# A change to a kernel

A Trainium2 kernel in raw Bass. Each change is traced through the code before it is run; then its result is given, and at the end why.

## The inputs

From the reference program:

~~~python
D_MODEL = 1024
BATCH = 1
SEQ = 128
DEPTH = 2
DEC_BATCH = 1
DEC_SEQ = 512
PAST_LEN = 128
GRID_W = 64
POS_BASE = 10000.0
N_EVEN = (DEPTH + 1) // 2
N_ODD = DEPTH // 2
N_DIR = 2
A_HEADS = 12
A_HEAD_DIM = 64
D_A = A_HEADS * A_HEAD_DIM
DECAY_LORA = 64
AAA_LORA = 64
GATE_LORA = 128
B_GROUPS = 4
B_GROUP_DIM = 64
D_B = B_GROUPS * B_GROUP_DIM
D_C = 512
CONV_WIDTH = 31
D_HEADS = 4
D_HEAD_DIM = 128
D_D = D_HEADS * D_HEAD_DIM
CHUNK = 128
N_EXPERTS = 16
D_EXPERT = 1024
EC_FACTOR = 2
RMS_EPS = 1e-6
LN_EPS = 1e-5
GN_EPS = 64e-5
kernel_name = 'hybrid_rwkv7_fnet_conformer_gmlp_ec_moe_diffusion_step'
~~~

The reference program's inputs, by name, type and shape:

~~~text
x_prompt: float32 [1, 128, 1024]
x_sample: float32 [1, 512, 1024]
state_wkv: float32 [1, 1, 2, 12, 64, 64]
c: float32 [1, 1024]
c_ctx: float32 [1024]
mod_w: float32 [2, 1024, 6144]
mod_b: float32 [2, 6144]
norm_mix: float32 [2, 1024]
norm_ffn: float32 [2, 1024]
final_norm: float32 [1024]
ev_w_in: float32 [1, 1024, 2560]
ev_w_out: float32 [1, 1024, 1024]
ev_mu_rkv: float32 [1, 3, 768]
ev_mu_wag: float32 [1, 3, 1024]
ev_w0: float32 [1, 2, 768]
ev_w1: float32 [1, 2, 1024, 64]
ev_w2: float32 [1, 2, 64, 768]
ev_a0: float32 [1, 2, 768]
ev_a1: float32 [1, 2, 1024, 64]
ev_a2: float32 [1, 2, 64, 768]
ev_g1: float32 [1, 1024, 128]
ev_g2: float32 [1, 128, 768]
ev_k_k: float32 [1, 768]
ev_k_a: float32 [1, 768]
ev_r_k: float32 [1, 12, 64]
ev_gn_w: float32 [1, 768]
ev_gn_b: float32 [1, 768]
od_w_in: float32 [1, 1024, 2048]
od_w_out: float32 [1, 1024, 1024]
od_conv_w: float32 [1, 31, 512]
od_conv_b: float32 [1, 512]
od_cln_g: float32 [1, 512]
od_cln_b: float32 [1, 512]
od_vln_g: float32 [1, 512]
od_vln_b: float32 [1, 512]
od_w_s: float32 [1, 4, 128, 128]
od_b_s: float32 [1, 4, 128]
moe_router: float32 [2, 1024, 16]
moe_router_b: float32 [2, 16]
moe_w_gate: float32 [2, 16, 1024, 1024]
moe_w_up: float32 [2, 16, 1024, 1024]
moe_w_down: float32 [2, 16, 1024, 1024]
~~~

## The kernel

This version passes the check below. Parts that the changes do not touch are left out, as marked.

~~~python
from contextlib import ExitStack, contextmanager
import numpy as np
import concourse.bass as bass
from concourse import mybir
ALU = mybir.AluOpType
ACT = mybir.ActivationFunctionType
AX = mybir.AxisListType
F32 = mybir.dt.float32
F32R = mybir.dt.float32r
U8 = mybir.dt.uint8
U32 = mybir.dt.uint32
P = 128
# ... lines 13 to 15 left out
T = NS + NP
# ... lines 17 to 19 left out
HP = 6
# ... lines 21 to 49 left out
def build(nc, t):
    ctx = ExitStack()
    with ctx:
        def sb(name, shape, dt=F32):
            return ctx.enter_context(nc.sbuf_tensor(name, shape, dt))
        lasting, passing = {}, {}
        scope = []
        def sem(name):
            if name.startswith(("slab", "act_done", "dve_done", "pool_done", "sp_done", "pe_done", "swdma")):
                if name not in lasting:
                    lasting[name] = ctx.enter_context(nc.semaphore(name))
                return lasting[name]
            if name not in passing:
                passing[name] = scope[-1].enter_context(nc.semaphore(name))
            return passing[name]
# ... lines 65 to 85 left out
        ps = ctx.enter_context(nc.psum_tensor("ps", [P, 8, 512], F32))
        psf = ps[:, :, :].rearrange("p b n -> p (b n)")
        def pair(q):
            return psf[:, q * 1024:q * 1024 + T]
# ... lines 90 to 109 left out
        def routing_scratch():
            flat = work["lora"][:, :, :].rearrange("p s n -> p (s n)")
# ... lines 112 to 117 left out
        def fold_router(dve, l):
            wr, br, parts, shifted = routing_scratch()
            wg, mean = routing_weights()
# ... lines 121 to 124 left out
            for r in range(2):
                dve.tensor_tensor(wg[:, :, r, 0:E], wr, bcast(gain[:, 2 * l + 1, :, r], 2, E), ALU.mult).then_inc(dve_done, 1)
# ... lines 127 to 131 left out
            pe.matmul(ps[:, 7, 256:256 + 2 * E], ones[:, :], routing_scratch()[3].rearrange("p r e -> p (r e)"), start=True, stop=True).then_inc(sem("bias_summed"), 1)
# ... lines 133 to 135 left out
            dve.wait_ge(sem("bias_summed"), 1).then_inc(sem("bias_summed"), -1)
# ... lines 137 to 151 left out
        def sum_and_route_first(pe):
            wg, mean = routing_weights()
# ... lines 154 to 159 left out
            for r, a, b in SEGS:
                for i in range(4):
                    route_add(pe, i, wg[:, i, r], x[:, i], (a, b), stop=i == 3 and r == 1)
        def sum_and_route_next(pe):
            wg, mean = routing_weights()
# ... lines 165 to 168 left out
            for r, a, b in SEGS:
                for i in range(3):
                    route_add(pe, i, wg[:, 4 + i, r], x[:, 4 + i], (a, b), stop=(i, r) not in ((0, 0), (1, 1), (2, 1)))
        def sum_and_route_last(pe):
            wg, mean = routing_weights()
            pe.wait_ge(sem("xsq_ready"), 1).then_inc(sem("xsq_ready"), -1)
            route_add(pe, 0, wg[:, 7, 0], x[:, 7], (0, NS), stop=True)
            route_add(pe, 3, mean, h[:, 3], (0, NS), stop=True)
            route_add(pe, 1, wg[:, 7, 1], x[:, 7], (NS, T), stop=True)
# ... lines 178 to 183 left out
        def copy_sums(act, q=3):
            act.wait_ge(sem("xsums_ready"), 1).then_inc(sem("xsums_ready"), -1)
            act.activation(h[:, 4], pair(q), ACT.Copy).then_inc(sem("xsums_copied"), 1)
# ... lines 187 to 191 left out
        def keep_busy(pe, bank, n):
            for _ in range(n):
                pe.matmul(ps[:, bank, 0:P], ident, ident, start=True, stop=True)
# ... lines 195 to 217 left out
        act_done, dve_done, pool_done, sp_done = (sem(e + "_done") for e in ("act", "dve", "pool", "sp"))
        @contextmanager
        def mixer_memory(layer):
            with ExitStack() as mem:
                mix = mem.enter_context(nc.sbuf_tensor(f"mix_{layer}", [P, KC, T], F32))
                lora = mem.enter_context(nc.sbuf_tensor(f"lora_{layer}", [P, 3, T], F32))
# ... lines 224 to 226 left out
                area = mem.enter_context(nc.sbuf_tensor(f"wk_{layer}", [P, size], F32))
                work.update(area=area, size=size, mix=mix, lora=lora, tables=tables, m8=m8)
# ... lines 229 to 237 left out
        def expert_memory(layer):
            with ExitStack() as mem:
                def tile(name, shape, dt=F32):
                    work[name] = mem.enter_context(nc.sbuf_tensor(f"{name}_{layer}", shape, dt))
# ... lines 242 to 284 left out
        def norm(l, n, prefetch=None):
            with stage() as block:
# ... lines 287 to 293 left out
                def _(pe):
                    keep_busy(pe, 0, 5)
# ... lines 296 to 352 left out
        def mod_turn(pe, parts, bank=6):
# ... lines 354 to 358 left out
        def copy_rows(act):
            act.wait_ge(sem("rows_ready"), 1).then_inc(sem("rows_ready"), -1)
            act.activation(mod_rows(), psf[:, 6 * 512:8 * 512], ACT.Copy).then_inc(sem("rows_copied"), 1)
        def take_mods(dve, a, b, bank=6):
# ... lines 363 to 376 left out
        def opening():
            mix, lora = work["mix"], work["lora"]
# ... lines 379 to 388 left out
            xm = (lora, cv(3, T))
# ... lines 390 to 396 left out
            with stage() as block:
# ... lines 398 to 511 left out
                def _(act):
# ... lines 513 to 530 left out
                    for m in range(2):
                        act.activation(ufeat[:, m], pair(1 + m), ACT.Copy).then_inc(act_done, 1)
                    act.wait_ge(act_done, 2).then_inc(act_done, -2)
                    act.sem_inc(sem("u_sbuf"), 1)
                    for tt in range(NT):
                        act.wait_ge(sem("utok_ready"), 1).then_inc(sem("utok_ready"), -1)
                        act.activation(utok[:, tt].rearrange("p m k n -> p (m k n)"), ps[:, tt % 2], ACT.Copy).then_inc(sem("utok_copied"), 1)
                    for m in range(2):
                        act.wait_ge(sem("fourier_ready"), 1).then_inc(sem("fourier_ready"), -1)
                        act.activation(mix[:, HP + m], pair(1 + m), ACT.Copy).then_inc(sem("fourier_read"), 1)
                    for s in range(3):
                        act.wait_ge(sem("lora_ready"), 1).then_inc(sem("lora_ready"), -1)
                        act.activation(lora[:, s], pair(s), ACT.Copy if s == 1 else ACT.Tanh, scale=(1.0, 1.0, 0.5)[s]).then_inc(act_done, 1)
                        done(*(("half_sigmoid",) if s == 2 else ()))
                @block.vector
                def _(dve):
                    def done(n=1):
                        dve.wait_ge(dve_done, n).then_inc(dve_done, -n)
                    def prompt(c):
                        dve.wait_ge(sem("scaled_d"), 1).then_inc(sem("scaled_d"), -1)
                        dve.tensor_scalar(h[:, c, NS:T], h[:, c, NS:T], gain[:, 0, c, 1:2], mod[:, 0, 0, c, 1:2], ALU.mult, ALU.add).then_inc(dve_done, 1)
                        done()
                        dve.sem_inc(sem("h_prompt"), 1)
                    def mixed(c):
                        d, hc = dh[:, c % 2], h[:, c]
                        dve.wait_ge(sem("h_mixed"), 1).then_inc(sem("h_mixed"), -1)
                        dve.tensor_tensor(d[:, 1:T - 1], hc[:, 0:T - 2], hc[:, 2:T], ALU.add).then_inc(dve_done, 1)
                        done()
                        dve.tensor_copy(d[:, 0:NS + 1:NS], hc[:, 1:NS + 2:NS]).then_inc(dve_done, 1)
                        dve.tensor_copy(d[:, NS - 1:T:NP], hc[:, NS - 2:T - 1:NP]).then_inc(dve_done, 1)
                        done(2)
                        dve.scalar_tensor_tensor(d, d, 0.5, hc, ALU.mult, ALU.subtract).then_inc(dve_done, 1)
                        done()
                        if c >= 2:
                            dve.wait_ge(sem("xm_used"), 1).then_inc(sem("xm_used"), -1)
                        mu = V("mu_wag").rearrange("p (s c) -> p s c", s=3)
                        for s in range(3):
                            dve.scalar_tensor_tensor(xm[c % 2][:, s], d, mu[:, s, c:c + 1], hc, ALU.mult, ALU.add).then_inc(sem("xm_ready"), 1)
                    dve.memset(mod_wide(), 0.0).then_inc(dve_done, 1)
                    done()
                    dve.wait_ge(sem("th"), 1).then_inc(sem("th"), -1)
                    cond = V("cond").rearrange("p (c r) -> p c r", r=2)
                    dve.scalar_tensor_tensor(th, th, 1.0, cond, ALU.add, ALU.mult).then_inc(dve_done, 1)
                    done()
                    dve.tensor_scalar(mod_wide()[:, :, 30:32], th, 0.5, None, ALU.mult).then_inc(dve_done, 1)
                    done()
                    dve.sem_inc(sem("scond"), 1)
                    token_rates(dve)
                    take_mods(dve, 0, EARLY)
                    take_gain(dve, 0, 0)
                    dve.wait_ge(sem("spread"), 1).then_inc(sem("spread"), -1)
                    for c in range(KC):
                        dve.tensor_tensor(h[:, c, 0:NS], x[:, c, 0:NS], pair(0)[:, 0:NS], ALU.mult).then_inc(sem("scaled"), 1)
                        dve.tensor_tensor(h[:, c, NS:T], x[:, c, NS:T], pair(0)[:, NS:T], ALU.mult).then_inc(sem("scaled_d"), 1)
                        if c:
                            prompt(c - 1)
                    prompt(KC - 1)
                    for c in range(KC):
                        mixed(c)
                    dve.wait_ge(sem("half_sigmoid"), 1).then_inc(sem("half_sigmoid"), -1)
                    dve.tensor_scalar(lora[:, 2], lora[:, 2], 0.5, 0.5, ALU.mult, ALU.add).then_inc(dve_done, 1)
                    done()
        def out_weights():
            late = Carve()(3, KC, 256)
# ... lines 595 to 601 stand in the diff
                mm = pe.matmul(pair(OUT_AT[m])[:, a:b], out_weights()[m // 2][:, c, m % 2 * P:(m % 2 + 1) * P], mix[:, (c + 1) % HP if c < HP else c, a:b], start=first, stop=last)
            return mm
        EARLY_OUT = [c for c in range(KC) if c != HP - 1]
        def even_heads():
            mix, lora, wk = work["mix"], work["lora"], work["area"]
            ca = Carve()
            mat = ca(NT, 2, 2, 4, P)
            xx = ca(NT, 2, 2, 2, HD)
            yw = ca(NT, 2, 2, HD)
            us = Carve(ca.at - NT * 4 * HD)(2, NT, P)
            assert ca.at == PAIR0[0]
            win = ca(KC, 3, P)
            w2 = ca(2, P)
            wg = ca(P)
            hpv = ca(NHPV)
            hv = ca(NHPV + 13)
            warm = ca(1)
            gnv = ca(2)
            ar = ca(2, NT, 2, P)
            nb = ca(2, NT, P)
            kp = ca(2, NT, P)
            tokm = ca(NT, 4, P)
            vtok = ca(NT, P)
            s0 = ca(2, NT, P)
            rs = ca(4, P)
            bon = ca(T)
            lw0 = ca(T)
            rel = ca(2, NT, P + 1)
            eP = ca(2, NT, P + 1)
            eN = rel
            ec = ca(2, NT)
            ctr = ca(NT)
            stin = ca(2, HD)
            sout = ca(2, HD)
            stmp = ca(2, P)
            ecc = ca(2, NT)
            proj, shf, rkv, kk = x[:, 0:2], x[:, 2:4], x[:, 4:7], x[:, 7]
            lw = (lw0, kk)
            icl = (proj[:, 0], shf[:, 0])
            ysb, yc, ysq, root, gate = proj[:, 1], proj[:, 0], lw0, rkv[:, 1], shf[:, 1]
            place = (1, 0, 0)
            HALF_MU, HALF_W0, HALF_A0, HALF_KA, ONE_MU, ONE_KA = 12, 15, 17, 20, 21, 24
            headones = C("headones")
            eye64 = C("eye64")
            tri = C("tri").rearrange("p (z n) -> p z n", z=2)
            lv = work["m8"]
            invT = lambda g, z, hh, lo, hi: xx[lo:hi, g, z, 0, hh]
# ... lines 649 to 668 left out
            with stage() as block:
                @block.sync
                def _(sp):
# ... lines 672 to 680 left out
                    def load_gate(i):
                        sp.dma_start(wg, w2v[bass.ds(i, 1), :, 2].rearrange("a p n -> p (a n)")).then_inc(sem("wg_in"), 16)
# ... lines 683 to 717 left out
                def _(pe):
# ... lines 719 to 727 left out
                    def low_ranks(s, places):
                        for a, b in halves:
                            for z, q in enumerate(places):
                                last = pe.matmul(pair(q)[:, a:b], w2[z * HD:z * HD + HD, s], lora[z * HD:z * HD + HD, s, a:b], start=True, stop=True)
                                if b == T:
                                    last.then_inc(sem("e_ready"), 1)
                    def low_rank(s, z, q):
                        for a, b in halves:
                            last = pe.matmul(pair(q)[:, a:b], w2[z * HD:z * HD + HD, s], lora[z * HD:z * HD + HD, s, a:b], start=True, stop=True)
# ... lines 737 to 777 left out
                    def heads(following):
                        n = 0
                        for tt in range(NT):
# ... lines 781 to 793 left out
                            if tt == 0:
                                pe.wait_ge(sem("gate_read"), 1).then_inc(sem("gate_read"), -1)
# ... lines 796 to 870 left out
                        if following:
# ... lines 872 to 883 left out
                        with pe.Fori(0, LEVELS - 2) as lev:
# ... lines 885 to 893 left out
                            middle(0)
                            take("x_new", 2)
                            take("yw_copied", 1)
                            correct(3)
                            middle(1)
                            take("x_new", 2)
                            take("yw_copied", 1)
                            correct(4)
                            take("yw_copied", 1)
                            middle(2)
                            if following:
                                keys(lev)
                        take("x_new", 4)
                        correct(0, False)
                        take("yw_copied", 1)
                        middle(3)
                        correct(1, False)
                        take("yw_copied", 1)
                        middle(4)
                        take("x_new", 2)
                        correct(2, False)
                        corner_middle(0)
                        take("x_new", 2)
                        take("yw_copied", 1)
                        correct(3, False)
                        corner_middle(1)
                        take("x_new", 2)
                        take("yw_copied", 1)
                        correct(4, False)
                        take("yw_copied", 1)
                        corner_middle(2)
                        take("x_new", 2)
                        take("yw_copied", 1)
                        corner_middle(3)
                        corner(0)
                        corner(1)
                        take("x_new", 2)
                        take("yw_copied", 1)
                        corner_middle(4)
                        corner(2)
                        take("yw_copied", 1)
                        corner(3)
                        take("yw_copied", 1)
                        corner(4)
                        if following:
                            slot_read()
                            low_ranks(0, (2, 1))
                        else:
# ... lines 942 to 947 stand in the diff
                                if following:
                                    ahead(3 * j)
                                pe.wait_ge(sem("r_copied"), 1).then_inc(sem("r_copied"), -1)
                            for q, (z, tt) in enumerate(cells):
                                for hh in range(2):
                                    lo, hi = hh * HD, hh * HD + HD
                                    last = pe.matmul(ps[:, 7, q * P + lo:q * P + hi], mat[:, tt, z, hh, 0], rs[:, q, lo:hi], start=True, stop=True)
                            last.then_inc(sem("u_ready"), 1)
# ... lines 956 to 962 stand in the diff
                            if j == 1:
                                pe.wait_ge(sem("s_read"), 1).then_inc(sem("s_read"), -1)
                            for q, (z, tt) in enumerate(cells):
                                pe.matmul(ps[:, 4, q * P:(q + 1) * P], tokm[:, tt, 2 + z], vtok[:, tt], start=True, stop=False)
# ... lines 967 to 973 stand in the diff
                            for z in range(2):
                                last = pe.matmul(pair(3)[:, tt * P:(tt + 1) * P], s0[:, z, tt], ar[:, z, tt, 1], start=z == 0, stop=False)
                            if following and tt + 1 in QUERY_ENDS[1:]:
                                last.then_inc(sem("ar_read"), 1)
                            for z in range(2):
                                for hh, (lo, hi) in enumerate(HALF):
                                    pe.matmul(pair(3)[lo:hi, tt * P:(tt + 1) * P], us[:, z, tt, lo:hi], mat[:, tt, z, hh, 1], start=False, stop=False)
                            if tt == 0:
                                pe.wait_ge(sem("mat_joined"), 1).then_inc(sem("mat_joined"), -1)
                            for hh, (lo, hi) in enumerate(HALF):
                                last = pe.matmul(pair(3)[lo:hi, tt * P:(tt + 1) * P], vtok[:, tt, lo:hi], mat[:, tt, 0, hh, 3], start=False, stop=True)
                        last.then_inc(sem("y_ready"), 1)
                        if following:
# ... lines 987 to 993 stand in the diff
                            last = pe.matmul(pair(2)[:, a:b], headones, ysb[:, a:b], start=True, stop=True)
# ... lines 995 to 1003 stand in the diff
                    def slabs(a, b):
                        for n in range(a, b):
                            mod_slab(pe, n)
                    pe.wait_ge(sem("slab4"), 64).then_inc(sem("slab4"), -64)
                    project(K, 0, range(KC))
                    low_ranks(0, (1, 2))
                    slabs(18, 19)
                    slot_read(2)
                    low_ranks(1, (0, 1))
                    slabs(19, 20)
                    slot_read()
                    knorm(2)
                    slot_read()
                    project(Q, 0, range(KC))
                    slabs(20, 21)
                    slot_read()
                    project(VV, 1, range(KC))
                    slabs(21, 2 * PARTS)
                    slot_read(3)
                    mod_turn(pe, PARTS - EARLY, 5)
                    for i in range(HP - 1):
                        heads(True)
                    heads(False)
                @block.scalar
                def _(act):
                    def done(*names):
                        act.wait_ge(act_done, 1).then_inc(act_done, -1)
                        for name in names:
                            act.sem_inc(sem(name), 1)
                    def copy_raw(s, q, *names, parts=None):
                        if parts:
                            act.wait_ge(sem("keys_ready"), parts).then_inc(sem("keys_ready"), -parts)
                        else:
                            act.wait_ge(sem("e_ready"), 1).then_inc(sem("e_ready"), -1)
                        if s == VV:
                            act.wait_ge(sem("icl_used"), 1).then_inc(sem("icl_used"), -1)
                        act.activation(proj[:, place[s]], pair(q), ACT.Copy).then_inc(act_done, 1)
                        done("raw_ready", "e_read", *names)
                    def scale_raw(s):
                        act.activation(rkv[:, s], proj[:, place[s]], ACT.Identity, scale=hv[:, ONE_MU + s:ONE_MU + s + 1]).then_inc(act_done, 1)
                        done("raw_scaled")
                    def decay_tanh(z, lw=lw, q=None):
                        if z == 0:
                            act.wait_ge(sem("hv_act"), 1).then_inc(sem("hv_act"), -1)
                        act.wait_ge(sem("e_ready"), 1).then_inc(sem("e_ready"), -1)
                        act.activation(lw[z], pair(1 - z if q is None else q), ACT.Tanh, scale=0.5, bias=hv[:, HALF_W0 + z:HALF_W0 + z + 1]).then_inc(act_done, 1)
                        done("e_read", "lw_ready")
                    def icl_tanh(z, q, *names):
                        act.wait_ge(sem("e_ready"), 1).then_inc(sem("e_ready"), -1)
                        if z == 0:
                            act.wait_ge(sem("k_shifted"), 1).then_inc(sem("k_shifted"), -1)
                        act.activation(icl[z], pair(q), ACT.Tanh, scale=0.5, bias=hv[:, HALF_A0 + z:HALF_A0 + z + 1]).then_inc(act_done, 1)
                        done("e_read", "icl_ready", *names)
                    def rel_done():
                        act.wait_ge(sem("rel_ready"), 1).then_inc(sem("rel_ready"), -1)
                    def exps(z):
                        act.activation(eP[:, z], rel[:, z], ACT.Exp, scale=-EXPH / 2).then_inc(act_done, 1)
                        act.activation(eN[:, z], rel[:, z], ACT.Exp, scale=EXPH / 2).then_inc(act_done, 1)
                        act.wait_ge(act_done, 1).then_inc(act_done, -1)
                        done("exp_ready")
                    def k_squares():
                        act.wait_ge(sem("k_ready"), 1).then_inc(sem("k_ready"), -1)
                        act.activation(kk, rkv[:, K], ACT.Square, scale=hv[:, HPV["k_k"]:HPV["k_k"] + 1]).then_inc(act_done, 1)
                        done("sq_ready")
                    def k_root(q):
                        act.wait_ge(sem("e_ready"), 1).then_inc(sem("e_ready"), -1)
                        act.activation(kk, pair(q), ACT.Sqrt).then_inc(act_done, 1)
                        done("e_read", "knorm_root")
                    def copy_r(j, bank):
                        act.wait_ge(sem("r_ready"), 1).then_inc(sem("r_ready"), -1)
# ... lines 1074 to 1082 stand in the diff
                        act.activation(shf[:, 0], pair(1), ACT.Copy).then_inc(act_done, 1)
                        done("bonus_read", "bonus_copied")
                    def y_root():
                        act.wait_ge(sem("yvar_ready"), 1).then_inc(sem("yvar_ready"), -1)
                        act.activation(root, pair(1), ACT.Sqrt, scale=1.0 / HD, bias=eps[:, 2:3]).then_inc(act_done, 1)
                        done("yroot_ready")
                    def heads(following):
                        for tt in range(NT):
                            act.wait_ge(sem("tok_ready"), 1).then_inc(sem("tok_ready"), -1)
                            act.activation(tokm[:, tt].rearrange("p u n -> p (u n)"), ps[:, tt % 2], ACT.Copy).then_inc(act_done, 1)
                            done("tok_copied")
                            if tt == 3:
                                act.wait_ge(sem("vtok_ready"), 1).then_inc(sem("vtok_ready"), -1)
                                act.activation(vtok.rearrange("p t n -> p (t n)"), pair(1), ACT.Copy).then_inc(act_done, 1)
                                done("vtok_copied")
                        y_root()
                        act.sem_inc(sem("yvar_read"), 1)
                        copy_r(0, 1)
                        for u in range(NZ):
                            g, w = u % NT, 4 * HD if u < NZ - NT else 2 * HD
                            act.wait_ge(sem("yw_ready"), 1).then_inc(sem("yw_ready"), -1)
                            act.activation(yw[:, g].rearrange("p z h n -> p (z h n)")[:, 0:w], (middle_at(g) if u < NZ - NT else ps[:, mbank(g), 0:w]), ACT.Copy).then_inc(sem("yw_copied"), 1)
                            if following and u == NT + 2:
                                act.activation(warm, eps[:, 0:1], ACT.Tanh).then_inc(act_done, 1)
                                done()
                            if u == NZ - NT + 1:
                                act.wait_ge(sem("tail_done"), 1).then_inc(sem("tail_done"), -1)
                                if following:
                                    copy_raw(K, 0, parts=NT)
                        for first, end, bank in CORNERS:
                            n = end - first
                            act.wait_ge(sem("corner_ready"), 1).then_inc(sem("corner_ready"), -1)
                            act.activation(mat[0:HD, first:end, 0, :, 0, HD:P], ps[0:HD, bank, 0:n * P].rearrange("p (t h n) -> p t h n", t=n, h=2), ACT.Copy).then_inc(act_done, 1)
                            act.activation(mat[HD:P, first:end, 1, :, 0, 0:HD], ps[HD:P, bank, 0:n * P].rearrange("p (t h n) -> p t h n", t=n, h=2), ACT.Copy).then_inc(act_done, 1)
                            act.wait_ge(act_done, 1).then_inc(act_done, -1)
                            done("corner_copied")
                        if following:
                            decay_tanh(0, q=2)
                            scale_raw(K)
                        for j, cells in enumerate(steps):
                            if j:
                                copy_r(j, 6)
                            if following and j == ST - 1:
                                act.sem_inc(sem("states_read"), 1)
                            if following and j == 1:
                                rel_done()
                                exps(0)
                                rel_done()
                                k_squares()
                            if following and j == 2:
                                scale_raw(Q)
                            act.wait_ge(sem("u_ready"), 1).then_inc(sem("u_ready"), -1)
                            act.activation(cells_of(usf, j), ps[:, 7, 0:2 * P].rearrange("p (u n) -> p u n", u=2), ACT.Copy).then_inc(act_done, 1)
                            if j == 0:
                                act.activation(us[:, :, ST], ps[:, 7, 2 * P:4 * P].rearrange("p (u n) -> p u n", u=2), ACT.Copy).then_inc(act_done, 1)
                                act.wait_ge(act_done, 1).then_inc(act_done, -1)
                            done("u_copied")
                            if following:
                                if j == 0:
                                    decay_tanh(1, q=1)
                                    icl_tanh(0, 0)
                                    icl_tanh(1, 1)
                                if j == 1:
                                    exps(1)
                                    k_root(1)
                                    copy_raw(Q, 0)
                                if j == ST - 1:
                                    copy_raw(VV, 0, "win_free")
                                    scale_raw(VV)
                        if following:
                            act.wait_ge(sem("r_shifted"), 1).then_inc(sem("r_shifted"), -1)
                        act.wait_ge(sem("y_ready"), 1).then_inc(sem("y_ready"), -1)
# ... lines 1155 to 1164 stand in the diff
                        if not following:
                            y_root()
                    copy_raw(K, 0)
                    decay_tanh(0, q=1)
                    scale_raw(K)
                    decay_tanh(1, (lw0, bon), 2)
                    icl_tanh(0, 0)
                    icl_tanh(1, 1)
                    k_squares()
                    rel_done()
                    exps(0)
                    k_root(2)
                    rel_done()
                    exps(1)
                    copy_raw(Q, 0)
                    scale_raw(Q)
                    copy_raw(VV, 1, "win_free")
                    scale_raw(VV)
                    copy_rows(act)
                    act.wait_ge(sem("r_shifted"), 1).then_inc(sem("r_shifted"), -1)
                    act.wait_ge(sem("ahead_done"), 1).then_inc(sem("ahead_done"), -1)
                    act.sem_inc(sem("gate_read"), 1)
                    act.sem_inc(sem("gate_copied"), 1)
                    copy_bonus()
                    act.activation(ysq, rkv[:, VV], ACT.Square).then_inc(act_done, 1)
                    done("ysq_ready")
                    for i in range(HP - 1):
                        heads(True)
                    heads(False)
                @block.gpsimd
                def _(pool):
                    pool.memset(s0, 0.0).then_inc(pool_done, 1)
                    pool.memset(gnv, 0.0).then_inc(pool_done, 1)
                    pool.wait_ge(pool_done, 2).then_inc(pool_done, -2)
                    pool.sem_inc(sem("s0_zero"), 1)
                    with pool.Fori(0, HP) as i:
                        for s in (K, Q, VV):
                            src, out = proj[:, place[s]], shf[:, place[s]]
                            pool.wait_ge(sem("raw_ready"), 1).then_inc(sem("raw_ready"), -1)
                            pool.tensor_tensor(out[:, 1:T - 1], src[:, 0:T - 2], src[:, 2:T], ALU.add).then_inc(pool_done, 1)
                            pool.wait_ge(pool_done, 1).then_inc(pool_done, -1)
                            pool.tensor_copy(out[:, 0:NS + 1:NS], src[:, 1:NS + 2:NS]).then_inc(pool_done, 1)
                            pool.tensor_copy(out[:, NS - 1:T:NP], src[:, NS - 2:T - 1:NP]).then_inc(pool_done, 1)
                            pool.wait_ge(pool_done, 2).then_inc(pool_done, -2)
                            pool.sem_inc(sem("shf_ready"), 1)
                        pool.wait_ge(sem("invT_free"), 2).then_inc(sem("invT_free"), -2)
                        pool.tensor_copy(xx.rearrange("p g z k h n -> p (g z k h) n"), bcast(eye64, 1, NT * 8)).then_inc(pool_done, 1)
                        pool.wait_ge(pool_done, 1).then_inc(pool_done, -1)
# ... lines 1213 to 1218 left out
                def _(dve):
# ... lines 1220 to 1291 left out
                    def key_queries(following):
                        if following:
# ... lines 1294 to 1297 left out
                    def queries(k, following):
                        a, b = QUERY_ENDS[k], QUERY_ENDS[k + 1]
                        if following:
# ... lines 1301 to 1305 left out
                        if k == len(QUERY_ENDS) - 2:
                            dve.sem_inc(sem("invT_free"), 2 if following else 1)
# ... lines 1308 to 1325 left out
                    def y_gated(slot):
                        dve.wait_ge(sem("gate_copied"), 1).then_inc(sem("gate_copied"), -1)
                        dve.tensor_tensor(mix[:, slot].rearrange("p a n -> p (a n)"), yc, gate, ALU.mult).then_inc(dve_done, 1)
# ... lines 1329 to 1357 left out
                    def heads(i, following):
# ... lines 1359 to 1405 left out
                        if following:
# ... lines 1407 to 1410 left out
                        if following:
# ... lines 1412 to 1415 left out
                        if following:
                            normed_k()
                        advance(2)
                        if following:
# ... lines 1420 to 1429 left out
                        if not following:
                            for k in range(4):
                                y_rate(k)
                            y_scaled()
                            y_shifted()
                            y_gated(slice(0, 1))
                    dve.wait_ge(sem("s0_zero"), 1).then_inc(sem("s0_zero"), -1)
                    vectors()
                    shift(K)
                    decay(0)
                    decay(1, (lw0, bon))
                    key_features(0)
                    key_features(1)
                    normed_k()
                    norm_features(0)
                    norm_features(1)
                    shift(Q)
                    key_queries(False)
                    for k in range(2):
                        queries(k, False)
                    shift(VV)
                    bonus_input()
                    dve.sem_inc(sem("ahead_done"), 1)
                    take_mods(dve, EARLY, PARTS, 5)
                    dve.sem_inc(sem("ymean_read"), 1)
                    for l, n in ((0, 1), (1, 0), (1, 1)):
                        take_gain(dve, l, n)
                    for i in range(HP - 1):
                        heads(i, True)
                    heads(HP - 1, False)
        def out_proj(l):
            with stage() as block:
                @block.sync
                def _(sp):
                    load_router(sp, l)
                    sp.dma_start(x[:, :, :], t["xsave"].rearrange("(c p) n -> p c n", p=P)).then_inc(sem("x_back"), 16)
                    load_raw(sp, l, 0, 0)
                    sp.wait_ge(sem("first_out_used"), 1).then_inc(sem("first_out_used"), -1)
                    for n in range(1, RAW):
                        load_raw(sp, l, 0, n)
                @block.tensor
                def _(pe):
                    for m in range(KC):
                        if m < 2:
                            last = out_chunk(pe, m, HP - 1, False, True)
                        else:
                            if m % 2 == 0:
# ... lines 1477 to 1483 stand in the diff
                                if m == 2 and c == 0:
                                    last.then_inc(sem("first_out_used"), 1)
                        last.then_inc(sem("out_ready"), 1)
                        if m == KC - 2:
                            sum_and_route_first(pe)
                    sum_and_route_next(pe)
                    pe.wait_ge(sem("out_read"), 3).then_inc(sem("out_read"), -3)
                    sum_and_route_last(pe)
                    turn_route(pe)
                @block.scalar
                def _(act):
                    for m in range(KC):
                        square_x(act, m)
                    copy_sums(act)
                @block.gpsimd
                def _(pool):
                    make_diag(pool, l)
                @block.vector
                def _(dve):
# ... lines 1503 to 1509 stand in the diff
                            dve.scalar_tensor_tensor(x[:, m, a:b], pair(OUT_AT[m])[:, a:b], mod[:, l, 2, m, r:r + 1], x[:, m, a:b], ALU.mult, ALU.add).then_inc(dve_done, 1)
                        dve.wait_ge(dve_done, 2).then_inc(dve_done, -2)
                        dve.sem_inc(sem("out_read"), 1)
                        dve.sem_inc(sem("x_ready"), 1)
        def load_raw(sp, l, i, n):
            name, ee = (("moe_w_gate", 0), ("moe_w_up", 0), ("moe_w_gate", 1), ("moe_w_up", 1), ("moe_w_down", 0), ("moe_w_down", 1))[n // 2]
            w = t[name][l].rearrange("(q e) (k c p) n -> q e k p c n", e=2, k=2, p=P)
            src = w[i, ee, n % 2] if isinstance(i, int) else w[bass.ds(i, 1), ee, n % 2].rearrange("a p c n -> p (a c) n")
            sp.dma_start(raw[:, slot(l, n)], src).then_inc(sem(f"slab_raw{slot(l, n)}"), 16)
        def fetched_rows():
            return h[:, :, :].rearrange("p c n -> p (c n)")[0:CAP, 2 * D:4 * D].rearrange("p (e n) -> p e n", e=2)
        def fetch_rows(pool, ee, e):
            idx = work["idx"]
            pool.indirect_dma_start(fetched_rows()[:, ee], None, t["hrow"][:, :], bass.IndirectOffsetOnAxis(idx[:, e:e + 1], 0)).then_inc(sem(f"swdma_x{ee}"), 16)
        def routing(l):
            idx, val, pick, hrow = work["idx"], work["val"], work["pick"], work["rows"]
            idx_a, first_wins = work["idx_a"][:, :], work["first_wins"][:, :]
            cv = Carve()
            zero = cv(D)
            aff = cv(NT, E)
            lg = cv(NT, E)
            mx = cv(NT)
            warm = cv(1)
            HALF_N = NS // 2
            left = cv(3, HALF_N, parts=80)
            vi = cv(2, CAPS, parts=80)
            turned_vi = cv(2, CAPS, parts=80)
            m8v = vi[:, 1]
            A, B, PR = slice(0, E), slice(32, 32 + E), slice(64, 64 + E)
            def route_sync(sp):
                sp.dma_start(work["count"][:, :], t["count"]).then_inc(sem("count_in"), 16)
                if l == 1:
                    load_raw(sp, l, 0, RAW - 2)
                for tt in range(NT):
                    sp.wait_ge(sem("hrow_ready"), 2).then_inc(sem("hrow_ready"), -2)
                    sp.dma_start(t["hrow"][tt * P:(tt + 1) * P, :], hrow[:, tt]).then_inc(sem("rows_out"), 16)
            def route_pool(pool):
                pool.memset(left[:, 0], -1.0).then_inc(sem("left_ready"), 1)
                pool.wait_ge(sem("rows_out"), 16 * NT).then_inc(sem("rows_out"), -16 * NT)
                pool.wait_ge(sem("idx_ready"), 1).then_inc(sem("idx_ready"), -1)
                for ee in range(2):
                    fetch_rows(pool, ee, ee)
                pool.memset(zero, 0.0).then_inc(pool_done, 1)
                pool.wait_ge(pool_done, 1).then_inc(pool_done, -1)
                pool.sem_inc(sem("zero_ready"), 1)
            def route_tensor(pe):
                def turn_x(n):
# ... lines 1557 to 1576 left out
                keep_busy(pe, 0, 14)
# ... lines 1578 to 1583 left out
                keep_busy(pe, 0, 26)
            def route_scalar(act):
# ... lines 1586 to 1595 left out
                act.activation(left[B, 0], ps[B, 6, 0:HALF_N], ACT.Copy).then_inc(sem("second_left"), 1)
                for n in range(2 * NT):
                    act.wait_ge(sem("turned"), 1).then_inc(sem("turned"), -1)
                    act.activation(hrow[:, n // 2, 512 * (n % 2):512 * (n % 2) + 512], ps[:, n % 4], ACT.Copy, scale=tokstat[:, 1, n // 2:n // 2 + 1]).then_inc(act_done, 1)
# ... lines 1600 to 1668 left out
        def experts(l):
# ... lines 1670 to 1696 left out
            with stage() as block:
# ... lines 1698 to 1770 left out
                def _(pe):
# ... lines 1772 to 1843 left out
                    keep_busy(pe, 0, 4)
# ... lines 1845 to 1864 left out
                    keep_busy(pe, 2, 9)
# ... lines 1866 to 1869 left out
                def _(act):
                    def take_y(ee):
                        act.wait_ge(sem("y_low"), 1).then_inc(sem("y_low"), -1)
                        act.wait_ge(sem(f"ys{ee}_free_low"), 1).then_inc(sem(f"ys{ee}_free_low"), -1)
                        act.activation(ys[0:CAPS, ee, 0:512], ps[0:CAPS, bank_of(DOWN, ee)], ACT.Copy).then_inc(act_done, 1)
# ... lines 1875 to 1880 left out
                    def copy_hid(ee):
                        act.wait_ge(sem("samples_turned"), 1).then_inc(sem("samples_turned"), -1)
                        act.activation(hid_slots(XS[ee])[0], turned_hid(4 * ee)[0], ACT.Copy).then_inc(sem("hT_ready"), 1)
# ... lines 1884 to 1896 left out
                    act.activation(last_y[0:CAPS, 0:512], ps[0:CAPS, bank_of(DOWN, 1)], ACT.Copy).then_inc(sem("last_low"), 1)
# ... lines 1898 to 1986 left out
        def odd_mixer():
# ... lines 1988 to 2018 left out
            with stage() as block:
# ... lines 2020 to 2031 left out
                def _(pe):
# ... lines 2033 to 2067 left out
                    keep_busy(pe, 0, 5)
# ... lines 2069 to 2156 left out
                def _(act):
# ... lines 2158 to 2213 left out
                    for k, tts in enumerate(((0, 1), (2, 3), (4,))):
                        act.wait_ge(sem("vtok_ready"), 1).then_inc(sem("vtok_ready"), -1)
                        act.activation(vtok[:, tts[0]:tts[-1] + 1], ps[:, 2 * turned(k):2 * turned(k) + len(tts)], ACT.Copy).then_inc(act_done, 1)
# ... lines 2217 to 2391 left out
        both = np.stack([np.cos(a), np.sin(a)], axis=1) / np.sqrt(n * 64.0)
# ... lines 2393 to 2437 left out
~~~

## The check

Each version is built for the chip and then run in the instruction-level simulator with its race detector on. The run must end, and the outputs must be finite and agree with the reference within bounds. A version can fail by a data race, a semaphore race, a deadlock, NaN or inf, wrong values, a read of memory that it has not written, or a refusal by the build. The simulator fills memory that was never written with NaN and refuses most reads of bytes that still belong to an earlier tile. The race detector takes semaphore waits and drains, with what follows from them, as order. Queue order serves between TensorE's matmuls and transposes, except in the row-tile case below; on another engine it does not order a compute instruction's write after an earlier compute instruction's read, whatever the distance. It also counts as data races, when nothing orders them, two engines on one PSUM bank and 32-partition quadrant, reads included; two matmuls from different row tiles of one tiling mode into one bank and quadrant; and two Pool instructions in which different Q7 cores both read or both write the same 16 partitions, the cores being counted from each operand's start partition. A wait on an engine's compute instruction covers its earlier compute instructions. Most reads of SBUF or PSUM bytes last written under another tensor's name are refused, padding included.

## Change 1, to the kernel above

~~~diff
--- before.py
+++ after.py
@@ -595,7 +595,7 @@
             return [Carve(PAIR0[0])(KC, 256)] + [late[:, q] for q in range(3)]
         def load_out(sp, q, w):
             sp.dma_start(out_weights()[q], w[:, q * 256:(q + 1) * 256].rearrange("(c p) n -> p c n", p=P)).then_inc(sem(f"slab{q}"), 16)
-        OUT_AT = (3, 2, 0, 1, 2, 0, 1, 2)
+        OUT_AT = (0, 2, 3, 1, 2, 0, 1, 2)
         def out_chunk(pe, m, c, first, last):
             mix = work["mix"]
             for a, b in ((0, NS), (NS, T)):
@@ -942,6 +942,8 @@
                             keep_busy(pe, 5, 8)
                         pe.wait_ge(sem("corner_copied"), 2).then_inc(sem("corner_copied"), -2)
                         pe.wait_ge(sem("blocks_copied"), 1).then_inc(sem("blocks_copied"), -1)
+                        if not following:
+                            pe.wait_ge(sem("slab0"), 16).then_inc(sem("slab0"), -16)
                         for j, cells in enumerate(steps):
                             if j:
                                 old_state(j, 6)
@@ -956,7 +958,7 @@
                             if following:
                                 ahead(3 * j + 1)
                             if not following:
-                                keep_busy(pe, 5, 3)
+                                out_chunk(pe, 0, EARLY_OUT[2 * j], j == 0, False)
                             pe.wait_ge(sem("u_copied"), 1).then_inc(sem("u_copied"), -1)
                             if j == ST - 1:
                                 break
@@ -967,7 +969,7 @@
                                 last = pe.matmul(ps[:, 4, q * P:(q + 1) * P], tokm[:, tt, z], us[:, z, tt], start=False, stop=True)
                             last.then_inc(sem("s_ready"), 1)
                             if not following:
-                                keep_busy(pe, 5, 5)
+                                out_chunk(pe, 0, EARLY_OUT[2 * j + 1], False, False)
                             if following:
                                 ahead(3 * j + 2)
                         for tt in range(NT):
@@ -987,7 +989,7 @@
                             slot_read()
                         pe.wait_ge(sem("wg_in"), 16).then_inc(sem("wg_in"), -16)
                         for a, b in halves:
-                            last = pe.matmul(pair(0)[:, a:b], wg, lora[:, 2, a:b], start=True, stop=True)
+                            last = pe.matmul(pair(0 if following else 1)[:, a:b], wg, lora[:, 2, a:b], start=True, stop=True)
                         last.then_inc(sem("gate_ready"), 1)
                         pe.wait_ge(sem("y_sbuf"), 1).then_inc(sem("y_sbuf"), -1)
                         for a, b in halves:
@@ -995,9 +997,6 @@
                         last.then_inc(sem("ymean_ready"), 1)
                         if not following:
                             y_variance()
-                            pe.wait_ge(sem("slab0"), 16).then_inc(sem("slab0"), -16)
-                            for c in EARLY_OUT:
-                                out_chunk(pe, 0, c, c == 0, False)
                             pe.wait_ge(sem("ymean_read"), 1).then_inc(sem("ymean_read"), -1)
                             for c in EARLY_OUT:
                                 out_chunk(pe, 1, c, c == 0, False)
@@ -1074,9 +1073,9 @@
                         n = len(steps[j])
                         act.activation(rs[:, 0:n], ps[:, bank, 0:n * P].rearrange("p (u n) -> p u n", u=n), ACT.Copy).then_inc(act_done, 1)
                         done("r_copied")
-                    def copy_gate(*names):
+                    def copy_gate(q, *names):
                         act.wait_ge(sem("gate_ready"), 1).then_inc(sem("gate_ready"), -1)
-                        act.activation(gate, pair(0), ACT.Copy).then_inc(act_done, 1)
+                        act.activation(gate, pair(q), ACT.Copy).then_inc(act_done, 1)
                         done("gate_copied", "wg_free", *names)
                     def copy_bonus():
                         act.wait_ge(sem("bonus_sum"), 1).then_inc(sem("bonus_sum"), -1)
@@ -1155,10 +1154,10 @@
                         act.activation(ysb, pair(3), ACT.Copy).then_inc(act_done, 1)
                         done("y_sbuf", *(() if following else ("mat_free",)))
                         if following:
-                            copy_gate("gate_read")
+                            copy_gate(0, "gate_read")
                             copy_bonus()
                         else:
-                            copy_gate()
+                            copy_gate(1)
                         act.wait_ge(sem("yc_ready"), 1).then_inc(sem("yc_ready"), -1)
                         act.activation(ysq, yc, ACT.Square).then_inc(act_done, 1)
                         done("ysq_ready")
@@ -1477,7 +1476,7 @@
                                 pe.wait_ge(sem(f"slab{m // 2}"), 16).then_inc(sem(f"slab{m // 2}"), -16)
                             if m >= 4:
                                 pe.wait_ge(sem("out_read"), 2 if m == 4 else 1).then_inc(sem("out_read"), -2 if m == 4 else -1)
-                            if m == 4:
+                            if m == 5:
                                 sum_router(pe)
                             for c in range(KC):
                                 last = out_chunk(pe, m, c, c == 0, c == KC - 1)
@@ -1503,7 +1502,7 @@
                     fold_router(dve, l)
                     dve.wait_ge(sem("x_back"), 16).then_inc(sem("x_back"), -16)
                     for m in range(KC):
-                        if m == 4:
+                        if m == 5:
                             keep_route_bias(dve)
                         dve.wait_ge(sem("out_ready"), 1).then_inc(sem("out_ready"), -1)
                         for r, a, b in SEGS:
~~~

### Trace

1. The diff in order.
   - `OUT_AT`: output block 0 goes from pair 3 to pair 0, and block 2 from pair 0 to pair 3.
   - Last head, before the steps: PE now takes `slab0` there.
   - Steps: `keep_busy(pe, 5, 3)` and `keep_busy(pe, 5, 5)` become `out_chunk(pe, 0, EARLY_OUT[2*j])` and `[2*j+1]`, into pair 0.
   - Gate matmul: pair 1 instead of pair 0 in the last head.
   - After `y_variance`: the old `slab0` wait and the block 0 loop are removed.
   - `copy_gate(q, ...)`: reads pair 0 when following, pair 1 otherwise. Both calls are updated.
   - `out_proj`: `sum_router` and `keep_route_bias` move from m == 4 to m == 5.

2. Geometry. NT is 5, from `SEQ` 128 plus `DEC_SEQ` 512 over P. So NS = 512, NP = 128 and T = 640. Pair q is bank 2q in full plus columns 0..127 of bank 2q+1. Pair 0 is banks 0 and 1, pair 1 is 2 and 3, pair 2 is 4 and 5, pair 3 is 6 and 7. `out_chunk` writes 512 columns and then 128, so no matmul crosses a bank.

3. Are all early chunks issued? `EARLY_OUT` is 0,1,2,3,4,6,7. `us[:, :, ST]` takes the fifth chunk, so ST = 4. Trip j=0 issues entries 0 and 1 (c = 0, 1), j=1 issues 2 and 3 (c = 2, 3), j=2 issues 4 and 5 (c = 4, 6). Trip j=3 issues entry 6 (c = 7) and then meets `if j == ST - 1: break`. That is seven chunks, no index past the end. `start` is true only at j == 0, first half of the trip. The chunk for `HP - 1` comes in `out_proj` with `first=False, last=True`. The count closes.

4. Does each chunk read a finished `mix` slot? Chunk c < 6 reads `mix[:, (c+1) % HP]`, so c = 0..4 read slots 1..5, and c = 6, 7 read slots 6, 7, filled in `opening`. Slot 0 is written last by `y_gated(slice(0, 1))` and belongs to c = 5, which stays in `out_proj`. Slot 5 is the doubtful one: it belongs to the head before the last, whose tail runs on DVE inside the last `heads` call. ACT waits `tail_done` at `u == NZ - NT + 1` and then copies the corners, and PE waits `corner_copied` 2 before the steps. In the following heads, ACT's `copy_raw(K, 0, ...)` overwrites `proj[:, 0]`, which is `yc`, right after `tail_done`, so that signal must cover the `y_gated` that reads `yc`. The DVE line that raises it is left out. On that reading slot 5 is ordered before j = 0, while its first use is at j = 2.

5. Is `slab0` available so early? `out_weights()[0]` is `Carve(PAIR0[0])(KC, 256)`, 2048 elements per partition, inside `win`, which starts at `PAIR0[0]` with 3072. `win_free` for its last use is raised by `copy_raw(VV, 0, "win_free")` in the fifth following head, so nothing of the last head need precede the load on account of memory. The three late slabs lie over `mat` and go with `mat_free`, which ACT raises only after `y_ready`. A sync queue that put `load_out(0)` behind `mat_free`, or behind the last state store, would now hang, since PE reaches the steps and `y_ready` only after `slab0`. The SP lines are left out. The separate placement of slab 0 is for loading it before `mat` is free, so the printed lines show no cycle. The semaphore is taken once, 16 of 16: the old wait is deleted.

6. Who else touches banks 0 and 1 while block 0 accumulates? `copy_r(0, 1)` reads bank 1, but ACT runs it before the `yw` copies whose `yw_copied` PE has taken. A wait on an engine's compute instruction covers its earlier compute instructions. The ACT corner reads are covered by `corner_copied`; DVE's block copies by `blocks_copied`. During the steps the printed banks are 6 (old state), 7 (u), 4 (s), and then pair 3 (y). `ahead` and the `low_ranks` with `slot_read` run only when following.

7. Could a second `start=True` clear block 0's partial sum? The Trainium skill's PSUM page says a first matmul clears the written-bits of its whole bank over the quadrants it touches. After j = 0 the starts are in banks 4, 6 and 7, then the gate in 2 and 3, the mean in 4 and 5, the variance in pair 1 and block 1 in pair 2. The old gate in pair 0 would have destroyed the sum; the hunk moves it. In `out_proj` PE starts directly with the closing chunks of blocks 0 and 1, with no `keep_busy` on bank 0 ahead.

8. Gate in pair 1. PE writes it after `y_ready`. ACT copies `ysb`, then waits `gate_ready` and reads pair 1, then waits `yc_ready`, then raises `ysq_ready`. The variance matmul also targets pair 1, since `y_root` reads `pair(1)`. It needs `ysq`, raised after the gate copy completed by `done("gate_copied", ...)`. Earlier readers of banks 2 and 3 ended before the steps, by the waits in step 6. The wait line of `y_variance` is left out, but it consumes `ysq`. No same-bank overlap appears.

9. `out_proj` slot reuse. New pairs by m: 0, 2, 3, 1, 2, 0, 1, 2. At m=4 PE waits for two reads, so block 1 has left pair 2. At m=5 the total is three, covering block 0 in pair 0. At m=6 it is four, covering block 3 in pair 1. At m=7 it is five, covering block 4 in pair 2. Blocks 2 and 3 write pairs used in the preceding stage; `y_ready` and `yvar_ready` consumers ran there, and the stage's end lies between (its body is left out).

10. Bank 7 and the router bias. `sum_router` writes `ps[:, 7, 256:256 + 2 * E]` with `start=True`. Block 2 now has columns 0..127 of bank 7. At m == 4 only blocks 0 and 1 are known read, so DVE could still be reading bank 7. At m == 5 three reads are known, and block 2 is out. This is what the move is for. DVE: it handles m = 0..4, then waits `bias_summed` before taking block 5. PE needs only three `out_read`, which DVE gives before that wait. No cycle.

11. Does the later bias read race with `sum_and_route_first`, after block 6? The sums end in pair 3, since `copy_sums` reads it, so bank 7 is rewritten. The four `out_read` known then cover DVE through m = 3. In the old order `keep_route_bias` came after m = 3, in the new one after m = 4; neither is covered by that count. Squares sit in a ring of four (`h[:, 3]` serves block 7), so the first routine cannot wait for block 4's square either. The order must therefore come from a signal of its own in the left-out lines, which would serve the new place too: DVE needs only blocks up to 4 to raise it, and PE has issued 6 by then.

12. Operands: `out_chunk` is a K = 128 fp32 matmul as used elsewhere, with no mix of row tiles. ACT reads PSUM into SBUF. Nothing new for the build, and no memory growth.

13. Weighing. The riskiest new access is the early use of `slab0` and of mix slot 5. Slot 5 is closed by `tail_done` through `corner_copied`. The slab is closed by its own `slab0` wait, with a leftover chance of a hang in the unseen SP order. The gate move and the bias move each remove the conflict that the pair swap would create. The forecast is a pass.

Verdict before the run: it passes the check (chance of passing: 83 in 100).

### Result

The version passed the check.

## Why change 1 passed

A near version failed with a data race:

~~~text
PsumBankConflict: PSUM bank conflict (core 0): PE WRITE(ps) and the earlier DVE READ(ps) both use PSUM bank 7, partitions 0-31, and nothing orders them: the earlier instruction is DVE instruction #1112 and engine PE is only synchronized with DVE instructions through #1110.
[cut]
~~~

From that version to this one:

~~~diff
--- before.py
+++ after.py
@@ -1477,5 +1477,5 @@
                             if m >= 4:
                                 pe.wait_ge(sem("out_read"), 2 if m == 4 else 1).then_inc(sem("out_read"), -2 if m == 4 else -1)
-                            if m == 4:
+                            if m == 5:
                                 sum_router(pe)
                             for c in range(KC):
@@ -1503,5 +1503,5 @@
                     dve.wait_ge(sem("x_back"), 16).then_inc(sem("x_back"), -16)
                     for m in range(KC):
-                        if m == 4:
+                        if m == 5:
                             keep_route_bias(dve)
                         dve.wait_ge(sem("out_ready"), 1).then_inc(sem("out_ready"), -1)
~~~

The tightest place is PSUM bank 7 in `out_proj`. `OUT_AT` now puts block 2 in pair 3, which is bank 6 plus columns 0..127 of bank 7. `sum_router` writes `ps[:, 7, 256:256 + 2 * E]`. The columns are disjoint, but the rule goes by bank and 32-partition quadrant. The Trainium skill's PSUM page, the check's text and the message agree on this.

Before m = 4, PE has taken `out_read` 2, which covers DVE's reads of blocks 0 and 1 only. The wait at m = 5 takes one more and covers block 2. `if m == 5: sum_router(pe)` therefore places the write after DVE has left bank 7. DVE's `keep_route_bias` moves with it, and closes no cycle: DVE raises the third `out_read` before it.

The near version differs only in `if m == 4:` at both places. Its message names a PE write and DVE read #1112 on bank 7, with PE synchronized through #1110. The pair is likely the `sum_router` matmul and block 2's `scalar_tensor_tensor` over the last 128 columns.

In the kernel before the change, block 0 held pair 3, and the same two `out_read` protected m = 4. The near version on a chip is not run; by that page such overlap can raise `PSUM_COLLISION`.

The trace in hindsight. The forecast was right. Step 10 decided it: two reads known at m = 4, three at m = 5, and block 2 in bank 7. The near version's message bears this out. 

Several steps rested on left-out lines. Step 4 inferred which lines raise `tail_done` and which head fills slot 5. Step 5 could not see the SP order and left it open; that the late slabs lie over `mat` follows from the printed `late = Carve()(3, KC, 256)` and `mat = ca(NT, 2, 2, 4, P)`, but the wait that ties their load to `mat_free` is left out. Step 8 lacked the body of `y_variance`. Step 11 inferred a separate signal for the bias read, and its "ring of four" is inferred from `h[:, 3]` serving block 7, since `square_x` is left out.

The pass settles that the early `slab0` wait does not hang, and that slot 5 and the bias read are ordered in the simulator. It does not show which unseen line orders them.

To carry over. When a change moves an output block to other PSUM banks, recount the read-completion waits before every other writer of those banks, even one that writes disjoint columns, as `sum_router` does in bank 7.
